# A change to a kernel

A Trainium2 kernel in raw Bass for eight cores. Each change is traced through the code before it is run; then its result is given, and at the end why.

## The inputs

From the reference program:

~~~python
D_MODEL = 1024
BATCH = 1
SEQ = 1024
DEPTH = 1
SSM_EXPAND = 2
SSM_D_INNER = SSM_EXPAND * D_MODEL
SSM_HEAD_DIM = 64
SSM_HEADS = SSM_D_INNER // SSM_HEAD_DIM
SSM_GROUPS = 8
SSM_STATE = 128
SSM_CONV = 4
SSM_CHUNK = 256
SSM_XBC = SSM_D_INNER + 2 * SSM_GROUPS * SSM_STATE
SC_WIDTH = D_MODEL
SC_CONV = 3
D_IN_PROJ = SSM_D_INNER + SSM_XBC + SSM_HEADS + 4 * SC_WIDTH
SPLIT_Z = SSM_D_INNER
SPLIT_XBC = SPLIT_Z + SSM_XBC
SPLIT_DT = SPLIT_XBC + SSM_HEADS
SPLIT_SCB = SPLIT_DT + SC_WIDTH
SPLIT_SCC = SPLIT_SCB + SC_WIDTH
SPLIT_SCX = SPLIT_SCC + SC_WIDTH
N_BRANCH = 2
DN_ALPHA = (2 * DEPTH) ** 0.25
DN_BETA = (8 * DEPTH) ** -0.25
LN_EPS = 1e-5
RMS_EPS = 1e-5
DT_MIN = 1e-3
DT_MAX = 1e-1
kernel_name = "hybrid_ssd_shortconv_gated_merge"
_drawn_inputs = setup_inputs
def setup_inputs(seed: int = 0) -> dict:
    key = jax.random.key(seed)
    ks = jax.random.split(key, 20)
    f32 = jnp.float32
    nrm = lambda k, shape, sc: jax.random.normal(k, shape, f32) * sc
    u_dt = jax.random.uniform(ks[7], (DEPTH, SSM_HEADS), f32)
    dt0 = jnp.exp(u_dt * (math.log(DT_MAX) - math.log(DT_MIN)) + math.log(DT_MIN))
    dt_bias = dt0 + jnp.log(-jnp.expm1(-dt0))
    return {
        "x": nrm(ks[0], (BATCH, SEQ, D_MODEL), 1.0),
        "c": nrm(ks[1], (BATCH, D_MODEL), 1.0),
        "w_mod": nrm(ks[2], (DEPTH, D_MODEL, 3 * D_MODEL), 0.5 * D_MODEL ** -0.5),
        "b_mod": nrm(ks[3], (DEPTH, 3 * D_MODEL), 0.01),
        "w_in": nrm(ks[4], (DEPTH, D_MODEL, D_IN_PROJ), D_MODEL ** -0.5),
        "conv_ssm_w": nrm(ks[5], (DEPTH, SSM_CONV, SSM_XBC), SSM_CONV ** -0.5),
        "conv_ssm_b": nrm(ks[6], (DEPTH, SSM_XBC), 0.01),
        "dt_bias": dt_bias,
        "a_log": jnp.log(jax.random.uniform(ks[8], (DEPTH, SSM_HEADS), f32, 1.0, 16.0)),
        "d_skip": 1.0 + nrm(ks[9], (DEPTH, SSM_HEADS), 0.1),
        "ssm_norm_w": 1.0 + nrm(ks[10], (DEPTH, SSM_D_INNER), 0.1),
        "conv_sc_w": nrm(ks[11], (DEPTH, SC_CONV, SC_WIDTH), SC_CONV ** -0.5),
        "w_branch_a": nrm(ks[12], (DEPTH, SSM_D_INNER, D_MODEL), DN_BETA * SSM_D_INNER ** -0.5),
        "w_branch_b": nrm(ks[13], (DEPTH, SC_WIDTH, D_MODEL), DN_BETA * SC_WIDTH ** -0.5),
        "w_gate": nrm(ks[14], (DEPTH, D_MODEL, N_BRANCH * D_MODEL), D_MODEL ** -0.5),
        "b_gate": nrm(ks[15], (DEPTH, N_BRANCH * D_MODEL), 0.01),
        "w_out": nrm(ks[16], (DEPTH, D_MODEL, D_MODEL), DN_BETA * D_MODEL ** -0.5),
        "ln_g": 1.0 + nrm(ks[17], (DEPTH, D_MODEL), 0.1),
        "ln_b": nrm(ks[18], (DEPTH, D_MODEL), 0.01),
    }
def setup_inputs(seed=0):
    import zlib
    import numpy as np
    out = dict(_drawn_inputs(seed))
    spreads = {}
    factors = {'b_mod': 8.0,
     'conv_ssm_b': 8.0,
     'd_skip': 8.0,
     'ssm_norm_w': 6.386,
     'b_gate': 30.065,
     'ln_b': 5.848}
    for name, (base, spread) in spreads.items():
        noise = np.random.default_rng([zlib.crc32(name.encode()), seed]).standard_normal(out[name].shape)
        drawn = base * np.exp(spread * noise) if base else spread * noise
        out[name] = __import__('jax').numpy.asarray(drawn.astype(out[name].dtype))
    for name, factor in factors.items():
        out[name] = (out[name] * factor).astype(out[name].dtype)
    return out
~~~

## The kernel

This version passes the check below. Parts that the changes do not touch are left out, as marked.

~~~python
import numpy as np
import concourse.bass as bass
from concourse import mybir
F32 = mybir.dt.float32
F32R = mybir.dt.float32r
ALU = mybir.AluOpType
ACT = mybir.ActivationFunctionType
N_CORES = 8
P = 128
SEQ = 1024
D = 1024
KT = D // P
CH = SEQ // P
OWN = SEQ - P
HALF = 512
INNER = 2 * D
GROUPS = 8
GW = INNER // GROUPS
HEADS = 32
HPG = HEADS // GROUPS
HD = INNER // HEADS
HALO = 4
WIN = P + HALO
LN_EPS = 1e-5
RMS_EPS = 1e-5
# ... lines 26 to 34 left out
CONV_W = 0
CONV_B = CONV_W + 4 * 32
SC_W = CONV_B + 32
B_MOD = SC_W + 3 * 8
NORM_W = B_MOD + 16
# ... lines 40 to 47 left out
RAW, RING = 3, 5
TAIL_RAW = 4
AHEAD = RING - 1
CV = 2
# ... lines 52 to 55 left out
def schedule():
    own = {
        3: ([("C", 1)], [("SG", 0)]), 4: ([("SCC", 1)], [("SCX", 1)]), 5: ([], [("SB", 0)]),
        6: ([("C", 2)], [("SG", 1)]), 7: ([("SCC", 2), ("WA", 0)], [("WA", 1), ("SCX", 2)]), 8: ([], [("Z", 1)]),
        9: ([("C", 3)], [("SB", 1)]), 10: ([("SCC", 3), ("WA", 2)], [("WA", 3), ("SCX", 3)]), 11: ([], [("GT", 2)]),
        12: ([("C", 4)], []), 13: ([("SCC", 4), ("WA", 4)], [("WA", 5), ("SCX", 4)]), 14: ([], [("Z", 2)]),
        15: ([("C", 5)], []), 16: ([("SCC", 5), ("WA", 6)], [("WA", 7), ("SCX", 5)]), 17: ([], [("GT", 3)]),
        18: ([("C", 6)], [("SCC", 6)]), 19: ([("SCC", 7), ("WA", 8)], [("WA", 9), ("SCX", 6)]), 20: ([], [("Z", 3)]),
        21: ([("WA", 10), ("C", 7)], [("SCX", 7), ("WA", 11)]), 22: ([], [("GT", 1)]),
    }
# ... lines 66 to 83 stand in the diff
             ("lo", ("WO", 3, 0)), ("WO", 1), ("WO", 3)]
    return jobs
N_UNITS = {"first": 2, "P": 1, "C": 1, "SCC": 1, "SCX": 1, "Z": 4, "SG": 4, "SB": 4, "GT": 4,
           "WB": 2, "WA": 1, "WO": 2}
N_TFILLS = {"dt": 2, "dtT": 1, "decay": 1, "T": 2, "A": 1, "state": 1, "y": 1, "yT": 1, "qT": 1, "mT": 1, "gate": 2}
N_OFILLS = {"C": 1, "SCC": 1, "SCX": 1, "Z": 1, "SG": 1, "SB": 1, "GT": 1, "WB": 1, "WA": 1, "WO": 1}
def numbered():
    unit, tfill, ofill = {}, {}, {}
    n = t = o = 0
    for job in schedule():
        unit[job], tfill[job], ofill[job] = n, t, o
        n += N_UNITS.get(job[0], 0)
        t += N_TFILLS.get(job[0], 0)
        if job[0] in ("WB", "WO") and job[1] % 2:
# ... lines 98 to 106 left out
def build(nc, x, par_in, rows_in, w_mod, w_mod_gate, w_dt, w_units, out):
    jobs = schedule()
    unit, tfill, ofill, n_units = numbered()
# ... lines 110 to 115 left out
    def place(name, shape, dt=F32, at=None):
        size = (4 * int(np.prod(shape[1:])) + 31) // 32 * 32
        where = top[0] if at is None else at
        if at is None:
            top[0] += size
        return nc.alloc_sbuf_tensor_at(name, shape, dt, offset=where)
# ... lines 122 to 127 left out
    cv = place("cv", [P, CV, SEQ])
    th_at = top[0]
    th = place("th", [P, SEQ])
# ... lines 131 to 136 left out
    sz = place("sz", [P, INNER], at=xt_at)
# ... lines 138 to 165 left out
    dt_raw = place("dt_raw", [2 * HEADS, SEQ], at=xw_at + 3072)
    uf = place("uf", [P, 2, HALF], at=th_at)
    st = place("st", [P, GW])
    dx = place("dx", [P, GW])
# ... lines 170 to 176 stand in the diff
    prod = place("prod", [P, WIN])
    tz = place("tz", [P, HALF])
    ident = place("ident", [P, P])
    tri = place("tri", [P, P])
    strict = place("strict", [P, P])
# ... lines 182 to 188 stand in the diff
    a_t = place("a_t", [P, CH, HEADS])
    a_hi = place("a_hi", [P, HEADS], F32R)
    a_lo = place("a_lo", [P, HEADS])
# ... lines 192 to 196 left out
    mv = place("mv", [P, CH, 2])
    rstd = place("rstd", [P, CH])
    shift_x = place("shift_x", [P, CH], at=xw_at + 7424)
    sq = place("sq", [P, GROUPS])
    y_rstd = place("y_rstd", [P, GROUPS])
    eps = place("eps", [P, 2])
    stats_e, mv_e, rstd_e = stats[:, 0, :, :], mv[:, 0, :], rstd[:, 0:1]
# ... lines 204 to 213 left out
    ow = [nc.alloc_psum_tensor(f"ow{k}", [P, HALF], F32) for k in range(2)]
# ... lines 215 to 221 left out
    S = nc.alloc_semaphore
    consts = S("consts")
    par_in_s, heads_in, wdt_in = S("par_in"), S("heads_in"), S("wdt_in")
    x_in = [S(f"x_in{k}") for k in range(CH)]
    mod_in = [S(f"mod_in{k}") for k in range(MOD_RING)]
    raw_in = [S(f"raw_in{k}") for k in range(RAW + TAIL_RAW)]
    hi_done, lo_pool, lo_vec = S("hi_done"), S("lo_by_pool"), S("lo_by_vector")
    wdt_hi_s, wdt_lo_s = S("wdt_hi_done"), S("wdt_lo_done")
# ... lines 230 to 249 stand in the diff
    mb_s, mx_s, mhi_s, fin_s = S("mix_prepared"), S("mixed"), S("mixed_hi"), S("final_steps")
    out_ready, out_s = S("out_weighted"), S("out_stored")
# ... lines 252 to 259 stand in the diff
        m = n - tail
        if m < 0:
            return n % RAW
# ... lines 263 to 283 left out
    def wait_o_read(eng, o):
        eng.wait_ge(o_free[o % 2], o // 2 + 1)
# ... lines 286 to 294 left out
    def u_lo(tensor_tensor, eng, p, done, masked):
# ... lines 296 to 298 left out
        tensor_tensor(u2[:, 1, kt, hs], uf[:, p % 2, :], u2[:, 0, kt, hs], ALU.subtract).then_inc(done, 1)
        eng.wait_ge(done, u_lo_value(f))
# ... lines 301 to 307 left out
    with nc.Block() as block:
        @block.sync
        def _(sp):
# ... lines 311 to 317 left out
            def load_unit(n):
                if tail <= n < tail + TAIL_RAW:
                    wait_used(sp, ("P", 3 * GROUPS - 1))
# ... lines 321 to 329 left out
            sp.dma_start(par[:], par_in).then_inc(par_in_s, 16)
# ... lines 331 to 342 left out
            def load_gate_bias():
# ... lines 344 to 347 left out
                elif k:
                    wait_o_read(sp, ofill[("GT", GT_ORDER[k - 1])])
# ... lines 350 to 357 left out
            for n in range(2, n_units):
# ... lines 359 to 367 left out
                if n == unit[("WO", 0)]:
                    sp.wait_ge(h_s, 4)
                    wait_o_read(sp, ofill[("GT", 0)])
                    sp.dma_start(x_own[:], x[OWN:SEQ, :]).then_inc(late_in, 16)
                load_unit(n)
            for b in range(2):
                h = slice(HALF * b, HALF * (b + 1))
                sp.wait_ge(fin_s, 8 + b)
# ... lines 376 to 378 left out
        def _(act):
            a_ = nc.scalar
            split = [0]
            def split_hi(upto):
                while split[0] <= min(upto, n_units - 1):
                    n = split[0]
                    act.wait_ge(raw_in[raw_slot(n)], 16 * raw_loads(n))
                    if n >= RING:
# ... lines 387 to 398 stand in the diff
                f = u_order[p]
                kt, t = divmod(f, 2)
                act.wait_ge(x_filled, x_order.index(f) + 1)
                act.wait_ge(mod_ready, 2 * (kt // QT + 1))
                if p >= 2:
                    wait_u_lo(act, u_order[p - 2])
                a_.activation(uf[:, p % 2, :], x_bank(f), ACT.Identity, bias=shift[:, kt:kt + 1],
# ... lines 406 to 419 stand in the diff
            for p in range(2, 2 * KT):
                u_fill(p)
                if p in unit_after:
                    split_hi(unit_after[p])
                if p == 13:
                    act.wait_ge(wdt_in, 16)
                    a_.copy(wdt[:, :, 0:HEADS], wdt_raw[:]).then_inc(wdt_hi_s, 1)
            for job in jobs:
# ... lines 428 to 433 left out
                elif kind == "dt":
                    act.wait_ge(heads_in, 16)
                    a_.activation(exp_a[:], heads_row[:, R_ALOG:R_ALOG + HEADS], ACT.Exp).then_inc(exp_a_s, 1)
                    for k in range(2):
                        wait_t(act, t + k)
                        a_.copy(dt_raw[:, HALF * k:HALF * (k + 1)], tb[(t + k) % 2][0:2 * HEADS, :]
                                ).then_inc(t_free[(t + k) % 2], 1)
                elif kind == "tap":
                    ct = conv_tile(i)
                    wait_used(act, ("first", 0) if i < 2 else ("P", i))
                    if i >= CV:
                        wait_t(act, tfill[("T", i - CV)] + 1)
# ... lines 446 to 460 stand in the diff
                    act.wait_ge(dts, 2)
                    a_.activation(dtv[4][:], dtv[3][:], ACT.Ln).then_inc(dta, 1)
                elif kind == "decay":
                    wait_t(act, t)
                    a_.activation(wdec[:, 0:CH - 1, :].rearrange("p c h -> p (c h)"), tb[t % 2][:, 0:HEADS * (CH - 1)],
                                  ACT.Exp).then_inc(dta, 1)
                    a_.activation(dec_in[:], tb[t % 2][:, 256:256 + HEADS], ACT.Exp).then_inc(t_free[t % 2], 1)
                elif kind == "T" and tile_kind(i)[1] == 0:
                    g = tile_kind(i)[0]
                    act.wait_ge(silu_s, i + 1)
                    if g:
                        wait_t(act, tfill[("state", g - 1)])
                    a_.copy(b_own[:], cv[:, i % CV, OWN:SEQ]).then_inc(bo_s, 1)
                    for k in range(2):
                        wait_t(act, t + k)
                        a_.copy(bt[:, 4 * k:4 * k + 4, :], tb[(t + k) % 2][:].rearrange("p (c n) -> p c n", c=4)
                                ).then_inc(t_free[(t + k) % 2], 1)
                elif kind in ("C", "SCC", "SCX"):
                    k = win_count(job)
                    wait_used(act, job)
                    if k >= 2:
                        wait_o_read(act, ofill[win_jobs[k - 2]])
# ... lines 483 to 498 stand in the diff
                elif kind == "A":
                    if i:
                        wait_t(act, tfill[("y", i - 1)])
                    wait_t(act, t)
                    a_.activation(e_s[:].rearrange("p h l -> p (h l)"), tb[t % 2][:], ACT.Exp
                                  ).then_inc(t_free[t % 2], 1)
                elif kind == "gate":
                    for b in range(2):
                        wait_t(act, t + b)
                        a_.copy(acc_g[:, HALF * b:HALF * (b + 1)], tb[(t + b) % 2][:]).then_inc(t_free[(t + b) % 2], 1)
                elif kind == "yT":
                    wait_t(act, t)
                    if i:
                        wait_used(act, ("WA", 2 * i - 1))
                    for j in range(2):
                        a_.activation(y_hi[:, j, :], tb[t % 2][:, P * j:P * (j + 1)], ACT.Copy,
                                      scale=par[:, NORM_W + 2 * i + j:NORM_W + 2 * i + j + 1]).then_inc(yhi_s, 1)
                elif kind == "rms":
                    act.wait_ge(comb_s, 4 * (i + 1))
# ... lines 518 to 554 stand in the diff
                    u_lo(g_.tensor_tensor, pool, p, ulo_s, um_s)
                if f == 13:
                    pool.wait_ge(wdt_hi_s, 1)
# ... lines 558 to 566 stand in the diff
                    if g:
                        wait_t(pool, tfill[("A", g - 1)])
                    for am, a_own in ((am_hi, a_hi), (am_lo, a_lo)):
# ... lines 570 to 585 stand in the diff
                dve.wait_ge(x_in[c], 16)
                if c >= 2:
                    dve.wait_ge(ln_s, 3 * (c - 1))
                for k in range(2):
                    v.bn_stats(stats[:, c % 2, k, :], xt[:, c, HALF * k:HALF * (k + 1)]).then_inc(ln_s, 1)
                dve.wait_ge(ln_s, 3 * c + 2)
                v.bn_aggr(mv[:, c, :], stats[:, c % 2, :, :].rearrange("p a b -> p (a b)")).then_inc(ln_s, 1)
# ... lines 593 to 603 left out
            def add_gate_mod(m):
# ... lines 605 to 608 left out
                if m == 0:
                    v.tensor_scalar(acc_g[:], rows, par[:, C_VEC:C_VEC + 1], None, ALU.mult).then_inc(gate_s, 1)
                elif m < KT:
                    v.scalar_tensor_tensor(out=acc_g[:], in0=rows, scalar=par[:, C_VEC + m:C_VEC + m + 1], in1=acc_g[:],
                                           op0=ALU.mult, op1=ALU.add).then_inc(gate_s, 1)
                else:
                    v.tensor_tensor(acc_g[0:1, :], acc_g[0:1, :], rows[0:1, :], ALU.add).then_inc(gate_s, 1)
# ... lines 616 to 628 left out
            x_rstd(0)
            for k in range(KT):
                add_mod(0, k)
            x_stats(CH // 2)
            mod_columns(0)
# ... lines 634 to 640 stand in the diff
            for qd in range(1, QUARTERS):
                for k in range(KT):
# ... lines 643 to 646 left out
            for f in u_by_vector:
                p = u_order.index(f)
                dve.wait_ge(uhi_s, p + 1)
                u_lo(v.tensor_tensor, dve, p, ulo_vec, um_vec)
            def window(job):
                o = ofill[job]
                wait_used(dve, job)
                dve.wait_ge(win_s, win_count(job) + 1)
                return ow[o % 2][:, 0:WIN], win_lo[:, win_count(job) % 2, :], o_free[o % 2]
            def dt_steps(t):
                step = [0]
                def done(ins):
                    step[0] += 1
                    ins.then_inc(dts, 1)
                bias = heads_row[:, 0:HEADS].unsqueeze(1).broadcast_to([P, CH, HEADS])
# ... lines 662 to 664 left out
                v.tensor_tensor(dtv[0][:], parts[:, :, 0, :], bias, ALU.add).then_inc(dt_sum_s, 1)
                dve.wait_ge(dt_sum_s, 1)
                v.tensor_tensor(dtv[0][:], parts[:, :, 1, :], dtv[0][:], ALU.add).then_inc(t_free[t % 2], 1)
# ... lines 668 to 697 left out
            for job in jobs:
                kind, i = job
                t, o = tfill[job], ofill[job]
                if kind == "conv":
                    tile, c4 = cv[:, i % CV, :], 4 * conv_tile(i)
                    dve.wait_ge(tap_s, i + 1)
                    for k in range(1, 4):
# ... lines 705 to 718 stand in the diff
                    split_lo(unit[(i[0], i[1])] + i[2])
                elif kind == "dtT":
# ... lines 721 to 726 left out
                elif kind == "T" and tile_kind(i)[1]:
# ... lines 728 to 733 left out
                    for k in range(2):
# ... lines 735 to 738 left out
                        ins = v.tensor_tensor(xw[:, 4 * k:4 * k + 4, cols].rearrange("p c (h d) -> p c h d", h=2),
                                              bank[:].rearrange("p (c h d) -> p c h d", c=4, h=2), w, ALU.mult)
                        if k:
                            ins = v.tensor_tensor(dx[:, cols].rearrange("p (h d) -> p h d", h=2),
# ... lines 743 to 745 left out
                        ins.then_inc(t_free[(t + k) % 2], 1)
                elif kind == "C":
# ... lines 748 to 767 stand in the diff
                        dve.wait_ge(v_s, 4 * scx_before[job])
                    v.tensor_tensor(scc[:, i % 2, :], hi, lo, ALU.add).then_inc(free, 1)
                elif kind == "SCX":
                    hi, lo, free = window(job)
                    if i:
                        dve.wait_ge(v_s, 4 * i)
                    v.tensor_tensor(prod[:], hi, lo, ALU.add).then_inc(free, 1)
# ... lines 775 to 792 stand in the diff
                    wait_o_read(dve, ofill[("SG", i)])
                    v.tensor_tensor(dst, dst, ow[o % 2][:], ALU.mult).then_inc(o_free[o % 2], 1)
                elif kind == "GT":
                    k = GT_ORDER.index(i)
                    wait_used(dve, job)
                    dve.wait_ge(bg_in, 16 * (k + 1))
                    if k:
                        dve.wait_ge(tg_s, k)
                    v.tensor_tensor(tz[:], ow[o % 2][:], bg_of(k)[:], ALU.add).then_inc(o_free[o % 2], 1)
                elif kind == "state":
# ... lines 803 to 805 left out
                    v.tensor_copy(st[:], tb[t % 2][:, 0:GW]).then_inc(st_s, 1)
                    if i:
                        dve.wait_ge(m_s, i)
                    v.tensor_tensor(cbm[:], tb[t % 2][:, GW:GW + P], tri[:], ALU.mult).then_inc(t_free[t % 2], 1)
# ... lines 810 to 813 left out
                elif kind == "y":
# ... lines 815 to 818 left out
                    if i:
                        dve.wait_ge(sq_s, i)
                    v.tensor_tensor(yt[:].rearrange("p (h d) -> p h d", h=HPG),
                                    bank[:, 0:GW].rearrange("p (h d) -> p h d", h=HPG),
                                    heads_of(dec_in, i).unsqueeze(2).broadcast_to([P, HPG, HD]), ALU.mult
                                    ).then_inc(comb_s, 1)
                    dve.wait_ge(comb_s, 4 * i + 1)
                    v.tensor_tensor(yt[:], yt[:], dx[:], ALU.add).then_inc(comb_s, 1)
# ... lines 827 to 832 stand in the diff
                    dve.wait_ge(yhi_s, 2 * i + 2)
                    for j in range(2):
                        ins = v.scalar_tensor_tensor(out=y_lo[:, j, :], in0=tb[t % 2][:, P * j:P * (j + 1)],
                                                     scalar=par[:, NORM_W + 2 * i + j:NORM_W + 2 * i + j + 1],
                                                     in1=y_hi[:, j, :], op0=ALU.mult, op1=ALU.subtract)
                    ins.then_inc(t_free[t % 2], 1)
# ... lines 839 to 847 stand in the diff
                    dve.wait_ge(y_rstd_s, g + 1)
                    if g:
                        wait_o_read(dve, ofill[("WA", i - 2)])
                        ins = v.scalar_tensor_tensor(out=ya[:, h], in0=ow[o % 2][:], scalar=y_rstd[:, g:g + 1],
                                                     in1=ya[:, h], op0=ALU.mult, op1=ALU.add)
                    else:
                        ins = v.tensor_scalar(ya[:, h], ow[o % 2][:], y_rstd[:, g:g + 1], None, ALU.mult)
                    ins.then_inc(o_free[o % 2], 1)
                elif kind == "mix":
# ... lines 857 to 859 left out
                    dve.wait_ge(y_rstd_s, GROUPS)
                    v.scalar_tensor_tensor(out=mx[:, h], in0=ow[o % 2][:], scalar=y_rstd[:, GROUPS - 1:GROUPS],
                                           in1=tg[:, h], op0=ALU.mult, op1=ALU.mult).then_inc(o_free[o % 2], 1)
                    wait_o_read(dve, o)
                    dve.wait_ge(mb_s, 4 * i + 4)
                    v.tensor_tensor(mx[:, h], mx[:, h], mb[:, h], ALU.add).then_inc(mx_s, 1)
                elif kind == "WB":
                    b = i // 2
                    h = slice(HALF * b, HALF * (b + 1))
                    if i % 2 == 0:
                        dve.wait_ge(tg_s, 4)
                        v.tensor_scalar(tg[:, h], tg[:, h], 1.0, None, ALU.add).then_inc(mb_s, 1)
                        wait_o_read(dve, ofill[("WA", 2 * GROUPS - 4 + b)])
                        dve.wait_ge(mb_s, 4 * b + 1)
                        v.tensor_tensor(ya[:, h], ya[:, h], tg[:, h], ALU.mult).then_inc(mb_s, 1)
                    else:
                        wait_used(dve, job)
                        v.scalar_tensor_tensor(out=mb[:, h], in0=tg[:, D + HALF * b:D + HALF * (b + 1)], scalar=1.0,
                                               in1=ow[o % 2][:], op0=ALU.add, op1=ALU.mult).then_inc(o_free[o % 2], 1)
                        wait_o_read(dve, o)
                        dve.wait_ge(mb_s, 4 * b + 2)
                        v.tensor_tensor(mb[:, h], mb[:, h], ya[:, h], ALU.add).then_inc(mb_s, 2)
                elif kind == "qT":
                    wait_t(dve, t)
                    dve.wait_ge(v_s, 16 * (i + 1))
# ... lines 885 to 901 left out
                elif kind == "WO" and i % 2:
# ... lines 903 to 907 left out
                    v.scalar_tensor_tensor(out=res[:, h], in0=ow[o % 2][:], scalar=0.5, in1=acc_g[:, h],
                                           op0=ALU.mult, op1=ALU.mult).then_inc(fin_s, 1)
                    dve.wait_ge(fin_s, 3 * b + 1)
                    v.scalar_tensor_tensor(out=res[:, h], in0=x_own[:, h], scalar=ALPHA, in1=res[:, h], op0=ALU.mult,
                                           op1=ALU.add).then_inc(fin_s, 1)
                    dve.wait_ge(fin_s, 3 * b + 2)
                    v.bn_stats(stats_e[:, b, :], res[:, h]).then_inc(fin_s, 1)
            dve.wait_ge(fin_s, 6)
            v.bn_aggr(mv_e, stats_e.rearrange("p a b -> p (a b)")).then_inc(fin_s, 1)
            dve.wait_ge(fin_s, 7)
            for b in range(2):
                h = slice(HALF * b, HALF * (b + 1))
                v.scalar_tensor_tensor(out=res[:, h], in0=res[:, h], scalar=mv_e[:, 0:1], in1=lng_b[:, h],
                                       op0=ALU.subtract, op1=ALU.mult).then_inc(out_ready, 1)
# ... lines 922 to 931 stand in the diff
        def _(pe):
            mm = nc.tensor.matmul
# ... lines 934 to 945 left out
            def unit_block(bank, n, j, hi, lo):
                wait_lo(pe, n)
                for k in (2 * j, 2 * j + 1):
                    s, cs = n % RING, slice(HALF * (k % 2), HALF * (k % 2 + 1))
# ... lines 950 to 959 left out
            def x_transposes(f):
# ... lines 961 to 964 left out
                if f >= 4 and x_ring.index(f) >= 3:
                    pe.wait_ge(uf_s, u_order.index(x_ring[x_ring.index(f) - 3]) + 1)
# ... lines 967 to 977 left out
            def first_tile(n, f):
# ... lines 979 to 981 left out
                if k == 0:
                    pe.wait_ge(uf_s, u_order.index(2 * n + h) + 1)
# ... lines 984 to 990 stand in the diff
                x_transposes(f)
            first_tile(0, 0)
# ... lines 993 to 1014 left out
            for job in jobs:
# ... lines 1016 to 1025 left out
                elif kind == "P":
                    wait_lo(pe, n)
                    pe.wait_ge(conv_s, 3 * (i - 1))
                    tile_part(n, i, 0, range(KT))
                elif kind == "Q":
                    tile_part(unit[("P", i)], i, 1, range(KT)).then_inc(used, 1)
# ... lines 1032 to 1046 left out
                elif kind == "T":
                    pe.wait_ge(silu_s, i + 1)
# ... lines 1049 to 1080 left out
                elif kind == "state":
                    bank = t_bank(t)
                    for r in range(3):
# ... lines 1084 to 1090 stand in the diff
                elif kind == "y":
                    bank = t_bank(t)
                    pe.wait_ge(st_s, i + 1)
                    pe.wait_ge(m_s, i + 1)
                    mm(bank[:, 0:GW], c_own[:, i % 2, :], st[:], start=True, stop=True)
                    for h in range(HPG):
                        last = mm(bank[:, GW + HD * h:GW + HD * (h + 1)], e_s[:, h, :], xw[:, CH - 1, HD * h:HD * (h + 1)],
# ... lines 1098 to 1105 left out
                elif kind == "WA":
# ... lines 1107 to 1110 left out
                    for j in range(2):
                        cs = slice(HALF * j, HALF * (j + 1))
# ... lines 1113 to 1115 left out
                elif kind == "qT":
                    bank = t_bank(t)
                    wait_o_read(pe, ofill[("SB", i)])
# ... lines 1119 to 1143 left out
    for kind, i in schedule():
# ... lines 1145 to 1148 left out
        elif kind in ("C", "SCC", "SCX"):
            c0 = {"C": C_COL, "SCC": SCC_COL, "SCX": SCX_COL}[kind] + P * i
            units += stationary(w_in[:, c0:c0 + P])
        elif kind in ("Z", "SG", "SB"):
# ... lines 1153 to 1164 left out
def kernel(**inputs):
# ... lines 1166 to 1185 left out
    for core in range(N_CORES):
# ... lines 1187 to 1189 left out
        par = np.concatenate([conv_w, columns(a["conv_ssm_b"][0]), sc_w, *b_sc,
# ... lines 1191 to 1199 left out
~~~

## The check

Each version is built for the chip and then run in the instruction-level simulator with its race detector on. The run must end, and the outputs must be finite and agree with the reference within bounds. A version can fail by a data race, a semaphore race, a deadlock, NaN or inf, wrong values, a read of memory that it has not written, or a refusal by the build. The simulator fills memory that was never written with NaN and refuses most reads of bytes that still belong to an earlier tile.

## Change 1, to the kernel above

~~~diff
--- before.py
+++ after.py
@@ -66,18 +66,18 @@
     gate_mods = {5: (0, 1), 8: (2, 3), 11: (4, 5), 14: (6, 7, 8)}
     between = {16: [("qT", 0)], 19: [("gate", 0)], 22: [("qT", 1)]}
     jobs = [("first", 0), ("lo", ("P", 2, 0)), ("lo", ("C", 0, 0)), ("lo", ("SCC", 0, 0)), ("tap", 0), ("tap", 1),
-            ("conv", 0), ("dt", 0), ("conv", 1), ("silu", 0), ("silu", 1), ("P", 2), ("dtT", 0), ("Q", 2), ("T", 0),
+            ("conv", 0), ("dt", 0), ("conv", 1), ("P", 2), ("dtT", 0), ("Q", 2), ("T", 0),
             ("tap", 2), ("C", 0), ("decay", 0), ("SCC", 0), ("lo", ("SCX", 0, 0)), ("hi", ("P", 3, 0)),
-            ("conv", 2), ("silu", 2), ("Z", 0), ("T", 1), ("SCX", 0)]
+            ("conv", 2), ("Z", 0), ("T", 1), ("SCX", 0)]
     for i in range(3, 3 * GROUPS - 1):
         g, r = divmod(i, 3)
         jobs += [("P", i)] + (between.get(i, []) if r else [("A", g - 1)]) + [("Q", i), ("T", i - 1), ("tap", i)]
-        jobs += own[i][0] + [("conv", i), ("silu", i)] + own[i][1]
+        jobs += own[i][0] + [("conv", i)] + own[i][1]
         jobs += [("mod", m) for m in gate_mods.get(i, ())] + [(("state", "y", "yT")[r], g - 1)]
         jobs += [("rms", g - 1)] if r == 2 else []
     i, g = 3 * GROUPS - 1, GROUPS - 1
     jobs += [("P", i), ("yT", g - 1), ("A", g), ("Q", i), ("tap", i), ("hi", ("WA", 2 * g - 1, 0)), ("conv", i),
-             ("rms", g - 1), ("T", i - 1), ("silu", i), ("WA", 2 * g - 2), ("GT", 0), ("T", i), ("WA", 2 * g - 1),
+             ("rms", g - 1), ("T", i - 1), ("WA", 2 * g - 2), ("GT", 0), ("T", i), ("WA", 2 * g - 1),
              ("lo", ("WB", 0, 1)), ("state", g), ("lo", ("WB", 1, 1)), ("WB", 0), ("y", g), ("WB", 1), ("yT", g),
              ("lo", ("WB", 3, 1)), ("WB", 2), ("rms", g), ("WA", 2 * g), ("mix", 0), ("WB", 3), ("mT", 0), ("WA", 2 * g + 1),
              ("mix", 1), ("lo", ("WO", 2, 0)), ("WO", 0), ("mT", 1), ("lo", ("WO", 1, 0)), ("WO", 2),
@@ -170,7 +170,6 @@
     cbm = place("cbm", [P, P])
     b_own = place("b_own", [P, P])
     c_own = place("c_own", [P, 2, P])
-    c_th = place("c_th", [P, P])
     win_lo = place("win_lo", [P, 2, WIN])
     win = place("win", [P, WIN])
     scc = place("scc", [P, 2, WIN])
@@ -182,7 +181,8 @@
     strict_r = place("strict_r", [P, P], F32R)
     ones = place("ones", [P, P])
     par = place("par", [P, N_PAR])
-    half_w = place("half_w", [P, B_MOD])
+    mhalf = place("mhalf", [P, CH])
+    ms = place("ms", [P, CH])
     heads_row = place("heads_row", [P, 3 * HEADS])
     exp_a = place("exp_a", [P, HEADS], at=xw_at + 7168)
     dt_m = place("dt_m", [P, CH, HEADS])
@@ -230,20 +230,19 @@
     used = S("units_multiplied")
     t_filled, t_free = S("t_filled"), [S("t_free0"), S("t_free1")]
     o_free = [S("o_free0"), S("o_free1")]
-    half_s = S("params_halved")
-    ln_s, sqrt_s, rstd_s = S("ln_steps"), S("deviation"), S("rstd_ready")
+    ln_s, var_s, root_s, rstd_s = S("ln_steps"), S("variance_and_eps"), S("inverse_root"), S("rstd_ready")
     xn_act, xn_vec = S("x_normed_act"), S("x_normed_vec")
     sc_in = [S(f"w_sc_in{k}") for k in range(2 * QUARTERS)]
     mod_s, mod_sum, mod_ready, gate_s = S("mod_steps"), S("mod_summed"), S("mod_ready"), S("gate_steps")
     x_filled, uf_s, uhi_s, ulo_s, um_s = S("x_filled"), S("u_written"), S("u_hi"), S("u_lo"), S("u_masked")
     ulo_vec, um_vec = S("u_lo_by_vector"), S("u_masked_by_vector")
-    tap_s, conv_s, tanh_s, silu_s = S("first_tap"), S("taps_added"), S("conv_tanh"), S("tile_ready")
+    tap_s, conv_s, silu_s = S("first_tap"), S("taps_added"), S("tile_ready")
     dt_sum_s, dts, dta, exp_a_s = S("dt_parts_added"), S("dt_steps"), S("dt_act_steps"), S("exp_a_ready")
     bo_s = S("b_own_copied")
-    win_s, own_act, c_s, v_s = S("window_lo_copied"), S("own_tanh"), S("c_steps"), S("v_steps")
+    win_s, c_s, c_ready, v_s = S("window_lo_copied"), S("c_taps"), S("c_ready"), S("v_steps")
     am_s = S("am_ready")
     st_s, m_s, comb_s, sq_s = S("state_copied"), S("m_ready"), S("combine_steps"), S("squared")
-    rms_s, y_rstd_s = S("y_rms"), S("y_rstd_ready")
+    ms_s, y_rstd_s = S("y_mean_square"), S("y_rstd_ready")
     yhi_s = S("y_hi_written")
     tg_s, h_s = S("tg_ready"), S("h_steps")
     bg_in, late_in = S("gate_block_bias_in"), S("late_in")
@@ -252,8 +251,6 @@
     GT_ORDER = [i for kind, i in jobs if kind == "GT"]
     win_jobs = [job for job in jobs if job[0] in ("C", "SCC", "SCX")]
     win_count = win_jobs.index
-    own_tanhs = [job for job in jobs if job[0] in ("C", "Z", "SG")]
-    tanh_jobs = [job for job in jobs if job[0] in ("Z", "SG", "GT")]
     scx_before = {job: sum(k == "SCX" for k, _ in jobs[:n]) for n, job in enumerate(jobs)}
     tail = unit[("WA", 2 * GROUPS - 3)]
     def raw_slot(n):
@@ -387,12 +384,8 @@
                         act.wait_ge(used, n - RING + 1)
                     a_.copy(hi_unit(n), raw_unit(n)).then_inc(hi_done, 1)
                     split[0] += 1
-            def x_deviation(half):
-                cs = slice(CH // 2 * half, CH // 2 * (half + 1))
-                act.wait_ge(ln_s, 3 * CH // 2 * (half + 1))
-                a_.activation(rstd[:, cs], mv[:, cs, 1], ACT.Sqrt, bias=eps[:, 0:1]).then_inc(sqrt_s, 1)
             def normalise(c):
-                act.wait_ge(rstd_s, 2 * (c // (CH // 2)) + 2)
+                act.wait_ge(rstd_s, c // (CH // 2) + 1)
                 a_.activation(xt[:, c, :], xt[:, c, :], ACT.Identity, bias=shift_x[:, c:c + 1],
                               scale=rstd[:, c:c + 1]).then_inc(xn_act, 1)
             def u_fill(p):
@@ -406,14 +399,11 @@
                               scale=scale1[:, kt:kt + 1]).then_inc(uf_s, 1)
                 act.wait_ge(uf_s, p + 1)
                 a_.copy(u2[:, 0, kt, HALF * t:HALF * (t + 1)], uf[:, p % 2, :]).then_inc(uhi_s, 1)
-            act.wait_ge(consts, 2)
-            x_deviation(0)
             for c in range(CH // 2):
                 normalise(c)
             split_hi(1)
             for p in range(2):
                 u_fill(p)
-            x_deviation(1)
             for c in range(CH // 2, X_BY_SCALAR):
                 normalise(c)
             unit_after = {8: 2, 10: 3, 15: 4}
@@ -446,15 +436,13 @@
                         if tile_kind(i - CV)[1] == 0:
                             act.wait_ge(bo_s, tile_kind(i - CV)[0] + 1)
                     a_.activation(cv[:, i % CV, :], pair[i % 2][:], ACT.Identity,
-                                  bias=half_w[:, CONV_B + ct:CONV_B + ct + 1],
-                                  scale=half_w[:, 4 * ct + 3:4 * ct + 4]).then_inc(tap_s, 1)
+                                  bias=par[:, CONV_B + ct:CONV_B + ct + 1],
+                                  scale=par[:, 4 * ct + 3:4 * ct + 4]).then_inc(tap_s, 1)
                     if jobs[jobs.index(job) + 1][0] not in ("SCC", "SCX"):
                         split_hi(unit[job] - 1 + RING)
                 elif kind == "conv":
                     act.wait_ge(conv_s, 3 * (i + 1))
-                    if i:
-                        act.wait_ge(silu_s, i)
-                    a_.activation(th[:], cv[:, i % CV, :], ACT.Tanh).then_inc(tanh_s, 1)
+                    a_.activation(cv[:, i % CV, :], cv[:, i % CV, :], ACT.Silu).then_inc(silu_s, 1)
                 elif kind == "dtT":
                     act.wait_ge(dts, 1)
                     a_.activation(dtv[2][:], dtv[1][:], ACT.Exp, scale=-1.0).then_inc(dta, 1)
@@ -483,16 +471,12 @@
                     a_.copy(win_lo[:, k % 2, :], ow[o % 2][:, WIN:2 * WIN]).then_inc(win_s, 1)
                     split_hi(last_unit(job) + RING)
                     if kind == "C":
-                        act.wait_ge(c_s, 6 * i + 5)
-                        a_.activation(c_th[:], c_own[:, i % 2, :], ACT.Tanh).then_inc(own_act, 1)
+                        act.wait_ge(c_s, 4 * (i + 1))
+                        a_.activation(c_own[:, i % 2, :], c_own[:, i % 2, :], ACT.Silu).then_inc(c_ready, 1)
                 elif kind in ("Z", "SG"):
-                    k = tanh_jobs.index(job)
-                    if k and tanh_jobs[k - 1][0] != "GT":
-                        wait_o_read(act, ofill[tanh_jobs[k - 1]])
-                    elif k:
-                        act.wait_ge(tg_s, GT_ORDER.index(tanh_jobs[k - 1][1]) + 1)
+                    dst = (sz if kind == "Z" else q)[:, HALF * i:HALF * (i + 1)]
                     wait_used(act, job)
-                    a_.activation(tz[:], ow[o % 2][:], ACT.Tanh, scale=0.5).then_inc(own_act, 1)
+                    a_.activation(dst, ow[o % 2][:], ACT.Silu).then_inc(o_free[o % 2], 1)
                 elif kind == "GT":
                     wait_o_read(act, o)
                     a_.activation(tg[:, HALF * i:HALF * (i + 1)], tz[:], ACT.Tanh, scale=0.5).then_inc(tg_s, 1)
@@ -518,37 +502,46 @@
                     if i:
                         act.wait_ge(sq_s, i)
                     a_.activation(yt[:], y_g[:, i % 2, :], ACT.Square, accum_out=sq[:, i:i + 1]).then_inc(sq_s, 1)
-                    act.wait_ge(sq_s, i + 1)
-                    a_.activation(y_rstd[:, i:i + 1], sq[:, i:i + 1], ACT.Sqrt, bias=eps[:, 1:2], scale=1.0 / GW
-                                  ).then_inc(rms_s, 1)
                 elif kind == "mT":
                     wait_t(act, t)
                     a_.copy(m_hi[:, 4 * i:4 * i + 4, :], tb[t % 2][:].rearrange("p (c n) -> p c n", c=4)
                             ).then_inc(mhi_s, 1)
-            act.wait_ge(fin_s, 7)
-            a_.activation(rstd_e, mv_e[:, 1:2], ACT.Sqrt, bias=eps[:, 0:1]).then_inc(sqrt_s, 1)
         @block.gpsimd
         def _(pool):
             g_ = nc.gpsimd
-            g_.memset(eps[:, 0:1], LN_EPS).then_inc(consts, 1)
-            g_.memset(eps[:, 1:2], 4 * RMS_EPS).then_inc(consts, 1)
+            g_.memset(mhalf[:], -0.5).then_inc(consts, 1)
             g_.memset(ones[:], 1.0).then_inc(consts, 1)
-            pool.wait_ge(consts, 3)
+            pool.wait_ge(consts, 2)
             g_.affine_select(out=ident[:], in_=ones[:], compare_op=ALU.is_equal, fill=0.0, base=0,
                              pattern=[[-1, P]], channel_multiplier=1).then_inc(consts, 1)
             g_.affine_select(out=tri[:], in_=ones[:], compare_op=ALU.is_ge, fill=0.0, base=0,
                              pattern=[[1, P]], channel_multiplier=-1).then_inc(consts, 1)
             g_.affine_select(out=strict[:], in_=ones[:], compare_op=ALU.is_gt, fill=0.0, base=0,
                              pattern=[[-1, P]], channel_multiplier=1).then_inc(consts, 1)
-            pool.wait_ge(consts, 6)
+            pool.wait_ge(consts, 5)
             g_.tensor_copy(strict_r[:], strict[:]).then_inc(consts, 1)
             def split_lo(n):
                 pool.wait_ge(hi_done, n + 1)
                 g_.tensor_tensor(lo_unit(n), raw_unit(n), hi_unit(n), ALU.subtract
                                  ).then_inc(lo_pool, 1)
+            roots = [0]
+            def inverse_root(out, var, scale, eps, root, done):
+                roots[0] += 1
+                g_.tensor_scalar(ms[:, 0:root], var, scale, eps, ALU.mult, ALU.add).then_inc(var_s, 1)
+                pool.wait_ge(var_s, roots[0])
+                g_.tensor_tensor(out, ms[:, 0:root], mhalf[:, 0:root], ALU.pow).then_inc(done, 1)
+            def x_rstd(half):
+                cs = slice(CH // 2 * half, CH // 2 * (half + 1))
+                pool.wait_ge(ln_s, 3 * CH // 2 * (half + 1))
+                inverse_root(rstd[:, cs], mv[:, cs, 1], 1.0, LN_EPS, CH // 2, root_s)
+            def y_root(g):
+                pool.wait_ge(sq_s, g + 1)
+                inverse_root(y_rstd[:, g:g + 1], sq[:, g:g + 1], 1.0 / GW, RMS_EPS, 1, y_rstd_s)
             pool.wait_ge(par_in_s, 16)
+            x_rstd(0)
             for n in range(2):
                 split_lo(n)
+            x_rstd(1)
             for p, f in enumerate(u_order):
                 if f not in u_by_vector:
                     pool.wait_ge(uhi_s, p + 1)
@@ -558,9 +551,13 @@
                     g_.tensor_tensor(wdt[:, :, HEADS:2 * HEADS], wdt_raw[:], wdt[:, :, 0:HEADS], ALU.subtract
                                      ).then_inc(wdt_lo_s, 1)
             am_at = {unit[("P", min(3 * g + 3, 3 * GROUPS - 1))]: g for g in range(GROUPS)}
+            root_at = {unit[("P", 3 * g + 6)] + 1: g for g in range(GROUPS - 2)}
+            root_at[unit[("WA", 2 * GROUPS - 3)]] = GROUPS - 2
             for n in range(2, n_units):
                 if not lo_by_vector(n):
                     split_lo(n)
+                if n in root_at:
+                    y_root(root_at[n])
                 if n in am_at:
                     g = am_at[n]
                     pool.wait_ge(dts, 13)
@@ -570,16 +567,16 @@
                         g_.tensor_tensor(am[:], tri[:].unsqueeze(1).broadcast_to([P, HPG, P]),
                                          heads_of(a_own, g).unsqueeze(2).broadcast_to([P, HPG, P]), ALU.mult
                                          ).then_inc(am_s, 1)
+            y_root(GROUPS - 1)
+            pool.wait_ge(fin_s, 7)
+            inverse_root(rstd_e, mv_e[:, 1:2], 1.0, LN_EPS, 1, root_s)
         @block.vector
         def _(dve):
             v = nc.vector
             dve.wait_ge(par_in_s, 16)
-            v.tensor_scalar(half_w[:], par[:, 0:B_MOD], 0.5, None, ALU.mult).then_inc(half_s, 1)
             def x_rstd(half):
                 cs = slice(CH // 2 * half, CH // 2 * (half + 1))
-                dve.wait_ge(sqrt_s, half + 1)
-                v.reciprocal(rstd[:, cs], rstd[:, cs]).then_inc(rstd_s, 1)
-                dve.wait_ge(rstd_s, 2 * half + 1)
+                dve.wait_ge(root_s, half + 1)
                 v.scalar_tensor_tensor(out=shift_x[:, cs], in0=mv[:, cs, 0], scalar=-1.0, in1=rstd[:, cs],
                                        op0=ALU.mult, op1=ALU.mult).then_inc(rstd_s, 1)
             def x_stats(c):
@@ -634,7 +631,7 @@
             for c in range(CH // 2 + 1, CH):
                 x_stats(c)
             x_rstd(1)
-            dve.wait_ge(rstd_s, 4)
+            dve.wait_ge(rstd_s, 2)
             for c in range(X_BY_SCALAR, CH):
                 v.tensor_scalar(xt[:, c, :], xt[:, c, :], rstd[:, c:c + 1], shift_x[:, c:c + 1], ALU.mult, ALU.add
                                 ).then_inc(xn_vec, 1)
@@ -705,14 +702,8 @@
                         if k > 1:
                             dve.wait_ge(conv_s, 3 * i + k - 1)
                         v.scalar_tensor_tensor(out=tile[:, k:SEQ], in0=pair[i % 2][:, 0:SEQ - k],
-                                               scalar=half_w[:, c4 + 3 - k:c4 + 4 - k], in1=tile[:, k:SEQ],
+                                               scalar=par[:, c4 + 3 - k:c4 + 4 - k], in1=tile[:, k:SEQ],
                                                op0=ALU.mult, op1=ALU.add).then_inc(conv_s, 1)
-                elif kind == "silu":
-                    tile = cv[:, i % CV, :]
-                    dve.wait_ge(conv_s, 3 * (i + 1))
-                    dve.wait_ge(tanh_s, i + 1)
-                    v.scalar_tensor_tensor(out=tile, in0=th[:], scalar=1.0, in1=tile, op0=ALU.add, op1=ALU.mult
-                                           ).then_inc(silu_s, 1)
                 elif kind == "mod":
                     add_gate_mod(i)
                 elif kind == "lo":
@@ -748,20 +739,17 @@
                     hi, lo, free = window(job)
                     cc, c4 = c_own[:, i % 2, :], 4 * (24 + i)
                     if i:
-                        dve.wait_ge(c_s, 6 * i)
+                        dve.wait_ge(c_s, 4 * i)
                     if i >= 2:
                         wait_t(dve, tfill[("y", i - 2)])
                     v.tensor_tensor(win[:], hi, lo, ALU.add).then_inc(free, 1)
                     wait_o_read(dve, o)
-                    v.tensor_scalar(cc, win[:, HALO:WIN], half_w[:, c4 + 3:c4 + 4], half_w[:, CONV_B + 24 + i:CONV_B + 25 + i],
+                    v.tensor_scalar(cc, win[:, HALO:WIN], par[:, c4 + 3:c4 + 4], par[:, CONV_B + 24 + i:CONV_B + 25 + i],
                                     ALU.mult, ALU.add).then_inc(c_s, 1)
                     for k in range(1, 4):
-                        dve.wait_ge(c_s, 6 * i + k)
-                        v.scalar_tensor_tensor(out=cc, in0=win[:, HALO - k:WIN - k], scalar=half_w[:, c4 + 3 - k:c4 + 4 - k],
-                                               in1=cc, op0=ALU.mult, op1=ALU.add).then_inc(c_s, 2 if k == 3 else 1)
-                    dve.wait_ge(own_act, own_tanhs.index(job) + 1)
-                    v.scalar_tensor_tensor(out=cc, in0=c_th[:], scalar=1.0, in1=cc, op0=ALU.add, op1=ALU.mult
-                                           ).then_inc(c_s, 1)
+                        dve.wait_ge(c_s, 4 * i + k)
+                        v.scalar_tensor_tensor(out=cc, in0=win[:, HALO - k:WIN - k], scalar=par[:, c4 + 3 - k:c4 + 4 - k],
+                                               in1=cc, op0=ALU.mult, op1=ALU.add).then_inc(c_s, 1)
                 elif kind == "SCC":
                     hi, lo, free = window(job)
                     if scx_before[job]:
@@ -775,18 +763,13 @@
                     wait_o_read(dve, ofill[("SCC", i)])
                     wait_o_read(dve, o)
                     v.tensor_tensor(prod[:], prod[:], scc[:, i % 2, :], ALU.mult).then_inc(v_s, 1)
-                    taps = [half_w[:, SC_W + 3 * i + k:SC_W + 3 * i + k + 1] for k in range(3)]
+                    taps = [par[:, SC_W + 3 * i + k:SC_W + 3 * i + k + 1] for k in range(3)]
                     dve.wait_ge(v_s, 4 * i + 1)
                     v.tensor_scalar(v_sc[:, i, :], prod[:, HALO:WIN], taps[2], None, ALU.mult).then_inc(v_s, 1)
                     for k in (1, 0):
                         dve.wait_ge(v_s, 4 * i + 3 - k)
                         v.scalar_tensor_tensor(out=v_sc[:, i, :], in0=prod[:, HALO - 2 + k:WIN - 2 + k], scalar=taps[k],
                                                in1=v_sc[:, i, :], op0=ALU.mult, op1=ALU.add).then_inc(v_s, 1)
-                elif kind in ("Z", "SG"):
-                    dst = (sz if kind == "Z" else q)[:, HALF * i:HALF * (i + 1)]
-                    dve.wait_ge(own_act, own_tanhs.index(job) + 1)
-                    v.scalar_tensor_tensor(out=dst, in0=tz[:], scalar=1.0, in1=ow[o % 2][:], op0=ALU.add, op1=ALU.mult
-                                           ).then_inc(o_free[o % 2], 1)
                 elif kind == "SB":
                     dst = q[:, HALF * i:HALF * (i + 1)]
                     wait_used(dve, job)
@@ -827,6 +810,7 @@
                     dve.wait_ge(comb_s, 4 * i + 2)
                     v.tensor_tensor(yt[:], yt[:], bank[:, GW:2 * GW], ALU.add).then_inc(t_free[t % 2], 1)
                     wait_t_read(dve, t)
+                    wait_o_read(dve, ofill[("Z", i // 2)])
                     v.tensor_tensor(y_g[:, i % 2, :], yt[:], sz[:, GW * i:GW * (i + 1)], ALU.mult).then_inc(comb_s, 2)
                 elif kind == "yT":
                     wait_t(dve, t)
@@ -839,9 +823,6 @@
                 elif kind == "WA":
                     g, b = divmod(i, 2)
                     h = slice(HALF * b, HALF * (b + 1))
-                    if b == 0:
-                        dve.wait_ge(rms_s, g + 1)
-                        v.reciprocal(y_rstd[:, g:g + 1], y_rstd[:, g:g + 1]).then_inc(y_rstd_s, 1)
                     if g == GROUPS - 1:
                         continue
                     wait_used(dve, job)
@@ -922,10 +903,7 @@
             for b in range(2):
                 h = slice(HALF * b, HALF * (b + 1))
                 dve.wait_ge(out_ready, b + 1)
-                if b == 0:
-                    dve.wait_ge(sqrt_s, 3)
-                    v.reciprocal(rstd_e, rstd_e).then_inc(rstd_s, 1)
-                dve.wait_ge(rstd_s, 5)
+                dve.wait_ge(root_s, 3)
                 v.scalar_tensor_tensor(out=ob[:, h], in0=res[:, h], scalar=rstd_e[:, 0:1], in1=lnb_b[:, h],
                                        op0=ALU.mult, op1=ALU.add).then_inc(fin_s, 1)
         @block.tensor
@@ -984,7 +962,7 @@
                 last = tile_part(n, n, h, (k,))
                 if f == 2 * KT - 1:
                     last.then_inc(used, 1)
-            pe.wait_ge(consts, 6)
+            pe.wait_ge(consts, 5)
             x_transposes(0)
             mod_sums(0)
             for f in (2, 4, 6):
@@ -1084,7 +1062,7 @@
                         for k in range(2):
                             wait_t_read(pe, tfill[("T", 3 * i + r)] + k)
                     pe.wait_ge(bo_s, i + 1)
-                    pe.wait_ge(c_s, 6 * i + 6)
+                    pe.wait_ge(c_ready, i + 1)
                     for c in range(CH - 1):
                         mm(bank[:, 0:GW], bt[:, c, :], xw[:, c, :], start=c == 0, stop=c == CH - 2)
                     mm(bank[:, GW:GW + P], b_own[:], c_own[:, i % 2, :], start=True, stop=True).then_inc(t_filled, 1)
~~~

### Trace

1. The diff, hunk by hunk.
 - schedule: the `("silu", i)` jobs go.
 - buffers: `c_th` and `half_w` go; `mhalf` and `ms`, each [P, 8], come.
 - semaphores: `half_s`, `sqrt_s`, `tanh_s`, `own_act`, `rms_s` go; `var_s`, `root_s`, `c_ready` come; `ms_s` is declared.
 - ACT: the Sqrt steps go. `conv`, `C`, `Z` and `SG` use Silu straight into `cv`, `c_own`, `sz`, `q`. Taps read `par`.
 - Pool: `consts` loses one increment; `inverse_root` with `ALU.pow` makes `rstd`, `y_rstd` and `rstd_e`.
 - DVE: the reciprocals and the tanh products go; `y` gains a wait on `Z`.
 - PE: `consts` 6 becomes 5; `c_s` 6i+6 becomes `c_ready` i+1.

2. Scale factors. Old `cv` held x/2 and (tanh(x/2)+1)·x/2 is silu(x); Silu with full `par` weights gives the same, and likewise for `c_own`. Old `sz` was 2·silu(z), so `y_g` was doubled and eps was 4·RMS_EPS; now `sz` is silu(z) and eps is RMS_EPS. Old `q` carried 2 and the short-conv taps carried 0.5; now both carry 1. `GT` keeps its tanh, with the 0.5 at `WO`. The values agree.

3. `consts`. Two memsets give 2 and `pool.wait_ge(consts, 2)` follows; three selects give 5, and both Pool and PE wait for 5. `mhalf` is read only after Pool's wait at 5. This closes.

4. First `inverse_root` calls. `ln_s` rises by 3 per chunk, so half 0 waits 12 and half 1 waits 24. DVE finishes chunks 0..3, then waits `root_s` 1, forms `shift_x` and raises `rstd_s` to 1. ACT `normalise(0..3)` waits 1, chunks from 4 wait 2. Before `x_rstd(1)`, Pool runs `split_lo(0)` and `split_lo(1)`, which need `hi_done` 2; ACT makes those after `normalise(3)`. ACT then runs only `u_fill(0)` and `u_fill(1)`, neither of which reaches `wait_u_lo`. No cycle arises here.

5. Can a new `ms` write meet the previous pow's read? Call 1 follows a wait on `hi_done`, issued by ACT after `rstd_s` 1, itself after `root_s` 1. For y roots, Pool waits `sq_s` g+2. That Square needs DVE's `y(g+1)`, which stands after `WA 2g`, where DVE waited `y_rstd_s` g+1 (g=0: WA 0 in trip 7, y(1) later in trip 7; g=6: WA 12 before y(7)). Each pow has therefore ended before its `ms` bytes are rewritten.

6. `cv` and `c_own`. ACT's Silu on `cv` waits `conv_s` 3(i+1). The next tap into that slot waits for the T(i-2) fill, whose PE reads waited `silu_s`. `c_own`: DVE gives `c_s` 4 per tile, ACT waits 4(i+1), and PE waits `c_ready`. DVE's rewrite at i waits for the fill of y(i-2). Ordered.

7. `sz`, `q`, `tz`. ACT drains Z and SG with one `o_free` increment each, as DVE did. DVE `y(i)` waits for `Z i//2`: Z 1 is in trip 8 and y(2) in trip 10; Z 3 is in trip 20 and y(6) in trip 22. `SB` waits for `SG i`. `tz` is used by GT alone, guarded by `tg_s`. What `q` overlays is in left-out lines.

8. Middle y roots: can Pool block there? y_root(0) runs after `split_lo(unit[P 6] + 1)`. `sq_s` 1 comes from rms 0 in trip 5. With L the last unit of trip 5, a `split_hi` up to L+5 needs the raw slot of L+2 (RAW = 3), and L+2 is P 6 + 1, already split by Pool. Trips 8 to 20 repeat this. y_root(6) follows `split_lo` of WA 13. That unit's hi half needs WA 12 used, and PE can multiply WA 12 without the `y_rstd` that `y_root(6)` makes. No block.

9. Last y root. `y_root(GROUPS - 1)` is indented at the level of `for n in range(2, n_units)`, so it is issued only after every Pool `split_lo`. Who needs it? DVE `mix 0` has `dve.wait_ge(y_rstd_s, GROUPS)`, that is 8, before it writes `mx`. Can Pool's loop end without `mix 0`?
 - Unit order at the end, from the jobs and `N_UNITS` (WB 2, WA 1, WO 2): WA14, WB3.0, WB3.1, WA15, WO0.0, WO0.1, WO2.0, WO2.1, WO1.0, WO1.1, WO3.0, WO3.1.
 - The vector `lo` jobs among the WO units are WO2.0, WO1.0 and WO3.0. WO1.1 and WO3.1 have no `lo` job, so they fall to Pool.
 - `split_lo(n)` on Pool waits `hi_done` n+1. ACT makes hi n after `act.wait_ge(used, n - RING + 1)`, so unit n-5 must have been multiplied. For n = WO1.1, n-5 is WO0.0; for WO3.1 it is WO2.0.

10. Can WO0.0 be multiplied first? WO multiplies the transposed mix: the job order on PE is WB 3, mT 0, WA 15, WO 0, and ACT's `mT` copies the transpose into `m_hi`. mT 0 transposes `mx`, whose first half DVE completes in `mix 0` with `mx_s`. PE's WO and mT lines are left out, but the dataflow and PE's in-order queue leave no route to WO0 before `mx`. `used` stops at WB3.1 at the latest.

11. Does a tail exception open the ring? `TAIL_RAW` adds raw slots only; the `used` wait on the hi ring has `n >= RING` as its sole condition. The left-out line in `numbered()` follows a test on odd WB/WO, where halves accumulate into one output bank; the `lo` jobs name WO 1, 2 and 3 as separate units, so the unit count stands.

12. The cycle: Pool waits for `hi_done` of WO1.1; ACT waits for `used` of WO0.0; PE waits at mT 0 for `mx`; DVE waits in `mix 0` for `y_rstd_s` 8; the eighth increment is Pool's, behind its loop. Formerly ACT's Sqrt at rms 7 and DVE's reciprocal at WA 14 made this value, with no Pool step.

13. Remaining places. `rstd_e` on Pool waits `fin_s` 7 and gives `root_s` 3, which DVE waits for; it is never reached. The Trainium skill does not say whether Pool takes `ALU.pow` on two fp32 SBUF tensors; that stays a small risk of refusal.

14. Weighing. The cycle in step 12 depends on no timing and holds on every schedule; no race or wrong value was found before it. The forecast is that the run stops near the end, with Pool, ACT, PE and DVE waiting on each other.

Verdict before the run: it deadlocks (chance of passing: 4 in 100).

### Result

The version deadlocked.

~~~text
DeadlockException: Deadlock detected!
simulate(): machine quiescent with 22 timeline(s) still parked — deadlock:
  core 0 I-1301: parked on SemWait { wait: SyncWait { sync_type: semaphore, id: 128, ant_name: Some("t_filled"), wait_mode: sem_ge_imm, wait_value: Some(89), wait_reg: None }, receive_overhead_ns: 8 }
  core 0 I-1686: parked on SemWait { wait: SyncWait { sync_type: semaphore, id: 122, ant_name: Some("hi_done"), wait_mode: sem_ge_imm, wait_value: Some(124), wait_reg: None }, receive_overhead_ns: 35 }
  core 0 I-2694: parked on SemWait { wait: SyncWait { sync_type: semaphore, id: 176, ant_name: Some("y_rstd_ready"), wait_mode: sem_ge_imm, wait_value: Some(8), wait_reg: None }, receive_overhead_ns: 7 }
  core 0 I-441: parked on SemWait { wait: SyncWait { sync_type: semaphore, id: 185, ant_name: Some("final_steps"), wait_mode: sem_ge_imm, wait_value: Some(8), wait_reg: None }, receive_overhead_ns: 0 }
[cut]
~~~

## Trying a fix

Steps 9 to 12 found this cycle. `y_rstd_ready` 8 is the wait in `mix 0`; `hi_done` 124 is Pool's `split_lo(123)`, unit WO2.1, two Pool splits earlier than step 9 says; `t_filled` 89 is ACT at mT 0. The last root must precede that split.

~~~diff
--- before.py
+++ after.py
@@ -554,4 +554,5 @@
             root_at = {unit[("P", 3 * g + 6)] + 1: g for g in range(GROUPS - 2)}
             root_at[unit[("WA", 2 * GROUPS - 3)]] = GROUPS - 2
+            root_at[unit[("WO", 2)]] = GROUPS - 1
             for n in range(2, n_units):
                 if not lo_by_vector(n):
@@ -568,5 +569,4 @@
                                          heads_of(a_own, g).unsqueeze(2).broadcast_to([P, HPG, P]), ALU.mult
                                          ).then_inc(am_s, 1)
-            y_root(GROUPS - 1)
             pool.wait_ge(fin_s, 7)
             inverse_root(rstd_e, mv_e[:, 1:2], 1.0, LN_EPS, 1, root_s)
~~~

Pool reached its wait for unit 123 and ACT passed rms 7 in the failed run, so a root placed after unit 122 finds `sq_s` 8 without any later split. It then releases `mix 0`, mT 0 and the remaining units. `ms` is still ordered by `sq_s` 8, and no count changes. The remaining risk is a fault in the last steps, which never ran, such as the root for `rstd_e` or wrong values. Chance of passing: 88 in 100.

The patched version passed the check.

The run confirms the patch: it cures the cycle, gives up no part of the change, and keeps every count; it was not run on a chip. One phrase in the try's cause is wrong. "two Pool splits earlier" should be two units, one Pool split: unit 124 is WO1.0, a vector `lo` job. ACT's place at mT 0 rests partly on the left-out `wait_t`.

## Why change 1 failed

The deciding rule is this: one engine's queue is in order, so an instruction behind a wait that cannot be met is never issued. Before the change the eighth root was ACT's Sqrt in rms 7 and DVE's reciprocal at WA 14, ahead of `mix 0` and outside Pool's queue. A chip would hang too (not run): the debugging page of the Trainium skill lists unsatisfiable semaphore waits among the causes.

The trace in hindsight. The forecast was right. Steps 9 and 12 decided it: the eighth root behind Pool's loop, and `mix 0` waiting for it.

Step 9 is incomplete in "WO1.1 and WO3.1 have no `lo` job, so they fall to Pool": WO0.0, WO0.1 and WO2.1 have none either, and Pool stopped at WO2.1. Step 12 is false in "Pool waits for `hi_done` of WO1.1": that is unit 125 and would be a wait for 126. It is false too in "ACT waits for `used` of WO0.0": the message has ACT on `t_filled` 89. The hi half of unit 123 needs `used` 119, that is up to WB3.1, so ACT's place at `mT 0` likely holds it; which `split_hi` call makes it, and PE's own wait at mT 0, stand in left-out lines.

Steps 7, 10 and 11 touched left-out lines. The patched version uses the same `ALU.pow` calls, so the build's refusal feared in step 13 is settled; the chip is not.

To carry over. When a value's producer moves to another engine's in-order queue, number the waits ahead of its new place, and check that none of them needs, through the other engines, the consumer of that value; a call placed after a prefetch loop deserves this check first.
